# A change to a kernel

A Trainium2 kernel in Tile. Each change is traced through the code before it is run; then its result is given, and at the end why.

## The inputs

From the reference program:

~~~python
D_MODEL = 1024
BATCH = 1
SEQ = 1024
DEPTH = 1
CONV_WIDTH = D_MODEL // 2
RWKV_WIDTH = D_MODEL - CONV_WIDTH
RWKV_HEAD = 64
RWKV_HEADS = RWKV_WIDTH // RWKV_HEAD
CONV_K = 31
DECAY_LORA = 64
A_LORA = 64
GATE_LORA = 160
D_FF = 2816
FFN_CONV_K = 3
N_RWKV_IN = 3 * RWKV_WIDTH + DECAY_LORA + A_LORA + GATE_LORA
N_IN = 2 * CONV_WIDTH + N_RWKV_IN
RWKV_SPLITS = (RWKV_WIDTH, 2 * RWKV_WIDTH, 3 * RWKV_WIDTH,
               3 * RWKV_WIDTH + DECAY_LORA, 3 * RWKV_WIDTH + DECAY_LORA + A_LORA)
RMS_EPS = 1e-6
LN_EPS = 1e-5
LNX_EPS = 64e-5
kernel_name = 'hymba_conformer_rwkv7_convffn_adaln'
_drawn_inputs = setup_inputs
def setup_inputs(seed: int = 0) -> dict:
    key = jax.random.key(seed)
    ks = jax.random.split(key, 32)
    L = DEPTH
    nrm = lambda k, shape, s: jax.random.normal(k, shape, jnp.float32) * s
    return {
        'x': nrm(ks[0], (BATCH, SEQ, D_MODEL), 1.0),
        'c': nrm(ks[1], (BATCH, D_MODEL), 1.0),
        'ada_w': nrm(ks[2], (L, D_MODEL, 6 * D_MODEL), 0.5 * D_MODEL ** -0.5),
        'ada_b': nrm(ks[3], (L, 6 * D_MODEL), 0.02),
        'mix_pre_g': 1.0 + nrm(ks[4], (L, D_MODEL), 0.05),
        'mix_post_g': 1.0 + nrm(ks[5], (L, D_MODEL), 0.05),
        'w_in': nrm(ks[6], (L, D_MODEL, N_IN), D_MODEL ** -0.5),
        'conv_dw_w': nrm(ks[7], (L, CONV_K, CONV_WIDTH), CONV_K ** -0.5),
        'conv_dw_b': nrm(ks[8], (L, CONV_WIDTH), 0.02),
        'conv_ln_g': 1.0 + nrm(ks[9], (L, CONV_WIDTH), 0.05),
        'conv_ln_b': nrm(ks[10], (L, CONV_WIDTH), 0.02),
        'rwkv_mu': jax.random.uniform(ks[11], (L, N_RWKV_IN), jnp.float32),
        'w0': jax.random.uniform(ks[12], (L, RWKV_WIDTH), jnp.float32, minval=-5.0, maxval=1.0),
        'w2': nrm(ks[13], (L, DECAY_LORA, RWKV_WIDTH), 0.5 * DECAY_LORA ** -0.5),
        'a0': nrm(ks[14], (L, RWKV_WIDTH), 0.5),
        'a2': nrm(ks[15], (L, A_LORA, RWKV_WIDTH), 0.5 * A_LORA ** -0.5),
        'g2': nrm(ks[16], (L, GATE_LORA, RWKV_WIDTH), GATE_LORA ** -0.5),
        'k_k': 0.85 + nrm(ks[17], (L, RWKV_WIDTH), 0.05),
        'k_a': 1.0 + nrm(ks[18], (L, RWKV_WIDTH), 0.05),
        'r_k': nrm(ks[19], (L, RWKV_HEADS, RWKV_HEAD), 0.1),
        'lnx_g': 1.0 + nrm(ks[20], (L, RWKV_WIDTH), 0.05),
        'lnx_b': nrm(ks[21], (L, RWKV_WIDTH), 0.02),
        'w_out': nrm(ks[22], (L, D_MODEL, D_MODEL), D_MODEL ** -0.5),
        'ffn_pre_g': 1.0 + nrm(ks[23], (L, D_MODEL), 0.05),
        'ffn_post_g': 1.0 + nrm(ks[24], (L, D_MODEL), 0.05),
        'w_up': nrm(ks[25], (L, D_MODEL, 2 * D_FF), D_MODEL ** -0.5),
        'ffn_dw_w': nrm(ks[26], (L, FFN_CONV_K, 2 * D_FF), FFN_CONV_K ** -0.5),
        'ffn_dw_b': nrm(ks[27], (L, 2 * D_FF), 0.02),
        'w_down': nrm(ks[28], (L, D_FF, D_MODEL), D_FF ** -0.5),
    }
def setup_inputs(seed=0):
    import zlib
    import numpy as np
    out = dict(_drawn_inputs(seed))
    spreads = {}
    factors = {'mix_pre_g': 2.736,
     'mix_post_g': 3.394,
     'conv_dw_b': 7.297,
     'conv_ln_g': 15.844,
     'conv_ln_b': 38.348,
     'w2': 4.748,
     'k_k': 34.796,
     'k_a': 4.057,
     'lnx_g': 19.837,
     'lnx_b': 52.64,
     'ffn_pre_g': 2.963,
     'ffn_post_g': 4.189,
     'ffn_dw_b': 7.504}
    for name, (base, spread) in spreads.items():
        noise = np.random.default_rng([zlib.crc32(name.encode()), seed]).standard_normal(out[name].shape)
        drawn = base * np.exp(spread * noise) if base else spread * noise
        out[name] = __import__('jax').numpy.asarray(drawn.astype(out[name].dtype))
    for name, factor in factors.items():
        out[name] = (out[name] * factor).astype(out[name].dtype)
    return out
~~~

## The kernel

This version passes the check below. Parts that the changes do not touch are left out, as marked.

~~~python
import math
import numpy as np
import concourse.bass as bass
import concourse.tile as tile
from concourse import mybir
F32 = mybir.dt.float32
F32R = mybir.dt.float32r
AF = mybir.ActivationFunctionType
ALU = mybir.AluOpType
PSUM = bass.MemoryType.PSUM
DRAM = bass.MemoryType.DRAM
P = 128
D = 1024
T = 1024
HT = 512
NK = D // P
QT = HT // 2
CW = 512
NQ = 7
NFF = 2816
NU = NFF // P
NM = 2 * NU
KC = 31
DEC = math.exp(-0.5)
# ... lines 25 to 33 left out
NPV = _n
# ... lines 35 to 40 left out
NCC = _m
# ... lines 42 to 56 left out
def build(nc, tc, I, O):
    V, S, G, TE = nc.vector, nc.scalar, nc.gpsimd, nc.tensor
    cp = tc.alloc_tile_pool(name="const", bufs=1)
    wp = tc.alloc_tile_pool(name="w", bufs=3)
    dr = tc.alloc_tile_pool(name="dr", bufs=1, space=DRAM)
    hp = tc.alloc_tile_pool(name="hp", bufs=8)
    x0p = tc.alloc_tile_pool(name="x0p", bufs=1)
    def slot(pool, tag, name, n=HT, bufs=1, dt=F32):
        return pool.tile([P, n], dt, name=f"{tag}_{name}", tag=tag, bufs=bufs)
    x0 = [slot(x0p, "x", f"0_{k}", bufs=8) for k in range(NK)]
    pv = cp.tile([P, NPV], F32, name="pv")
    cst = cp.tile([P, NCC], F32, name="cst")
    w2a2 = cp.tile([P, 512], F32, name="w2a2")
# ... lines 70 to 77 left out
    def col(name, j=0, n=1):
        o = _cols[name] + j
        return pv[:, o:o + n]
    def cc(name, n):
        return cst[:, _cc[name]:_cc[name] + n]
    ident, bones, cblk = (cc(n, 128) for n in ("ident", "bones", "cblk"))
    nmean = cc("nmean", 1).broadcast_to([P, P])
    m_a, m_mq, m_off = cc("m_mq", 64), cc("m_mq", 65)[:, 1:], cc("m_off", 64)
    ones, hind = cc("ones", 1), cc("hind", 2)
    EPS_RMS, EPS_LN, EPS_LNX = 1e-6, 1e-5, 64e-5
    small = cp.tile([P, 6], F32, name="small")
# ... lines 89 to 91 left out
    om = cp.tile([P, 15], F32, name="om")
    V.tensor_scalar(om, col("mu", 0, 15), -1.0, 1.0, ALU.mult, ALU.add)
    V.tensor_scalar(oka, col("k_a", 0, 4), -0.5, 1.0, ALU.mult, ALU.add)
    mod = cp.tile([P, 48], F32, name="mod")
    sc = cp.tile([P, 8], F32, name="sc")
    V.tensor_scalar(sc, col("c", 0, 8), 0.5, None, ALU.mult)
    th = mod[:, 0:8]
    S.activation(th, sc, AF.Tanh, bias=ZERO)
    V.scalar_tensor_tensor(sc, th, 1.0, sc, ALU.add, ALU.mult)
    for name, j, n in (("w0", 0, 4), ("a0", 0, 4), ("k_a", 0, 4), ("conv_w", 0, 4 * KC),
                       ("ln_g", 0, 4), ("ln_b", 0, 4), ("ffn_w", 0, 3 * NU), ("ffn_b", 0, NU)):
        V.tensor_scalar(col(name, j, n), col(name, j, n), 0.5, None, ALU.mult)
    carry_q = cp.tile([P, 15], F32, name="carry_q")
    carry_z = cp.tile([P, NM, 2], F32, name="carry_z")
    ps_pool = tc.alloc_tile_pool(name="ps", bufs=1, space=PSUM)
    def bank(name, tag="s", bufs={"m": 2, "s": 1, "w": 2, "c": 1, "y": 1, "v": 1}):
        return ps_pool.tile([P, 512], F32, name=name, tag=tag, bufs=bufs[tag])
    def weight(src, name, n=512, pool=wp, bufs=3, e=G):
        w = slot(pool, "w", name, n, bufs)
        nc.sync.dma_start(w, src)
        hi = slot(pool, "wh", name, n, bufs, F32R)
        S.copy(hi, w)
        lo = slot(pool, "wl", name, n, bufs, F32R)
        e.tensor_tensor(lo, w, hi.bitcast(F32), ALU.subtract)
        return hi, lo
    spare, rate = iter(()), 1
    def project(ps, src, x, name, n=P, k0=0, k1=None, *args):
        K = len(x)
        for k0 in range(k0, k1 or K, 4):
            kn = min(4, K - k0)
            wh, wl = weight(src[:, k0 * n:(k0 + kn) * n], f"{name}_{k0}", kn * n, *args)
            for _ in range(rate):
                next(spare, None)
            for k in range(k0, k0 + kn):
                o = slice((k - k0) * n, (k - k0 + 1) * n)
                xh, xl = x[k]
                TE.matmul(ps, wh[:, o], xh, start=k == 0, stop=False)
                TE.matmul(ps, wh[:, o], xl, start=False, stop=False)
                TE.matmul(ps, wl[:, o], xh, start=False, stop=k == K - 1)
    def rstd(acc, name, rhs, nh, scale, epsv, guard=None, tag="x", b="m"):
        cps = bank(f"c_{name}", b)
        accs = acc if isinstance(acc, list) else [acc]
        n = 4 * nh * len(accs)
        for i in range(4 * len(accs)):
            TE.matmul(cps[:, i * nh:(i + 1) * nh], accs[i // 4][:, i % 4 * P:(i % 4 + 1) * P], rhs, start=True, stop=True)
        return rstd_of(cps, name, n, scale, epsv, guard, tag)
    def rstd_of(cps, name, n, scale, epsv, guard=None, tag="x"):
        r = cp.tile([P, n], F32, name=f"r_{name}", tag=f"rs{tag}", bufs=1 if n > 8 else 2)
        x = cp.tile([P, n], F32, name=f"rx_{name}", tag=f"rx{tag}", bufs=1)
        if guard is None:
            V.tensor_scalar(x, cps[:, :n], scale, epsv, ALU.mult, ALU.add)
        else:
            V.tensor_scalar(x, cps[:, :n], scale, guard * guard, ALU.mult, ALU.max)
        G.tensor_tensor(r, x, MHALF.broadcast_to([P, n]), ALU.pow)
        return r
    class Squares:
        def __init__(self, name, K, b):
            self.name, self.K, self.k, self.ps = name, K, 0, bank(f"c_{name}", b)
        def add(self, sq):
            for i in range(4):
                TE.matmul(self.ps[:, i:i + 1], sq[:, i * P:(i + 1) * P], ones, start=self.k == 0 and i == 0,
                          stop=self.k == self.K - 1 and i == 3, skip_group_check=True)
            self.k += 1
        def rstd(self):
            return rstd_of(self.ps, self.name, 4, 1.0 / D, EPS_RMS)
    def bcast(r, name, nh, rx=None, b="m"):
        rb = bank(f"rb_{name}", b)
        if nh > 1:
            rx = rx.rearrange("p (a j) -> p a j", a=4)
            S.copy(rx.rearrange("p a (h j) -> p (a h) j", h=nh), r.unsqueeze(2).broadcast_to([P, 4 * nh, P // nh]))
        for tt in range(4):
            lt = rx[:, tt] if nh > 1 else r[:, tt:tt + 1].broadcast_to([P, P])
            TE.matmul(rb[:, tt * P:(tt + 1) * P], lt, ident, start=True, stop=True)
        return rb
    def h_slot(name, dt=F32R):
        return slot(hp, "hl", name, HT, 9, dt)
    def modulate(x, g, b, name, e=None):
        hh = slot(hp, "hh", name, HT, 8, F32R)
        S.activation(x, x, AF.Identity, scale=g, bias=b)
        S.copy(hh, x)
        hl = h_slot(name)
        (e or G).tensor_tensor(hl, x, hh.bitcast(F32), ALU.subtract)
        return hh, hl
    def scaled(x, rb, g, b, name, vector):
        V.scalar_tensor_tensor(x, x, g, rb, ALU.mult, ALU.mult)
        hh, hl = slot(hp, "hh", name, HT, 8, F32R), None
        if vector:
            S.activation(hh, x, AF.Identity, bias=b)
            hl = h_slot(name)
            V.scalar_tensor_tensor(hl, x, b, hh.bitcast(F32), ALU.add, ALU.subtract)
        else:
            S.activation(x, x, AF.Identity, bias=b)
            S.copy(hh, x)
            hl = h_slot(name)
            G.tensor_tensor(hl, x, hh.bitcast(F32), ALU.subtract)
        return hh, hl
    def load_h(src, name):
        x = h_slot(f"x{name}", F32)
        nc.sync.dma_start(x, src)
        return x
    with first():
        sums = Squares("x0", 8, "m")
        for k in range(8):
            sq = slot(x0p, "sq", f"0{k}", bufs=3)
            S.activation(sq, x0[k], AF.Square, bias=ZERO)
            sums.add(sq)
        rb = bcast(sums.rstd(), "x0", 1)
    gm = mod[:, 8:16]
    def ada_cols(j, src, name, pool, tag, bufs, apool, atag, b="m", share=()):
        acc = slot(apool, atag, name, bufs=2 if share else 1)
        accs = [acc]
        for k in range(NK):
            w = slot(pool, tag, f"ad{name}_{k}", bufs=bufs)
            nc.sync.dma_start(w, src[k])
            if k % 8 in share:
                t = slot(apool, atag + "s", f"{name}_{k}", bufs=4)
                S.activation(t, w, AF.Identity, scale=sc[:, k:k + 1], bias=ZERO)
                if len(accs) == 1:
                    accs.append(t)
                else:
                    G.tensor_tensor(accs[1], accs[1], t, ALU.add)
            elif k == 0:
                V.tensor_scalar(acc, w, sc[:, 0:1], None, ALU.mult)
            else:
                V.scalar_tensor_tensor(acc, w, sc[:, k:k + 1], acc, ALU.mult, ALU.add)
            yield
        ps = bank(f"adr{name}", b)
        if share:
            V.tensor_tensor(acc, acc, accs[1], ALU.add)
        for m in range(4):
            TE.matmul(ps[:, m:m + 1], acc[:, m * P:(m + 1) * P], ones, start=True, stop=True)
        V.tensor_tensor(mod[:, j:j + 4], ps[:, 0:4], col("ada_b", j, 4), ALU.add)
    def ada_rest(groups, slab, ahead, last, b):
        todo = [(g, z, k) for g in groups for z in range(2) for k in range(NK)]
        tiles = {}
        def fetch(i):
            if i < len(todo):
                g, z, k = todo[i]
                tiles[i] = slab(i, f"adb{g}{z}_{k}")
                nc.sync.dma_start(tiles[i], I["ada2"][g, z, k])
        for i in range(ahead):
            fetch(i)
        for i, (g, z, k) in enumerate(todo):
            fetch(i + ahead)
            w, name = tiles.pop(i), f"b{g}{z}"
            if k == 0:
                acc = bank(f"ad{name}", b)
                V.tensor_scalar(acc, w, sc[:, 0:1], None, ALU.mult)
            else:
                o = last(name) if k == NK - 1 else acc
                V.scalar_tensor_tensor(o, w, sc[:, k:k + 1], acc, ALU.mult, ALU.add)
            if k == NK - 1:
                j = 16 + 8 * g + 4 * z
                ps = bank(f"adr{name}")
                for m in range(4):
                    TE.matmul(ps[:, m:m + 1], o[:, m * P:(m + 1) * P], ones, start=True, stop=True)
                V.tensor_tensor(mod[:, j:j + 4], ps[:, 0:4], col("ada_b", j, 4), ALU.add)
            yield
    h = [None] * NK
    started = {}
    def start(z):
        for part in (1, 0):
            j = part * 8 + 4 * z
            for _ in ada_cols(j, I["ada1"][part, z], f"a{part}{z}", x0p, "aw", 16, x0p, "aa", share=(2, 5)):
                pass
            if part == 1:
                V.scalar_tensor_tensor(gm[:, 4 * z:4 * z + 4], mod[:, j:j + 4], 1.0, col("mix_pre_g", 4 * z, 4), ALU.add, ALU.mult)
        for k in range(4 * z, 4 * z + 4):
            i = V.tensor_tensor(x0[k], x0[k], rb, ALU.mult)
            if z:
                tc.keep_in_program_order(i)
        for k in range(4 * z, 4 * z + 4):
            h[k] = modulate(x0[k], gm[:, k:k + 1], mod[:, k:k + 1], f"0_{k}", (V, G)[k % 2])
    with first():
        start(0)
    for i, (m, tag) in enumerate(zip((8, 10, 11, 12, 13, 14), "svwwcy")):
        started[m] = bank(f"p_first{m}", tag)
        project(started[m], I["w_in"][m], h, f"first{m}", P, 0, 4, x0p, 6, (G, V)[i % 2])
    nc.sync.dma_start(w2a2, I["w2a2"])
    with first():
        start(1)
    x0p.release()
    cv = tc.alloc_tile_pool(name="cv", bufs=1, side="right")
    rw = tc.alloc_tile_pool(name="rw", bufs=1, reuse_waits="tile")
    wk = tc.alloc_tile_pool(name="wk", bufs=1, reuse_waits="tile")
    tmp_pool = [rw]
    filler = [iter(())]
    def tmp(name, n=HT, dt=F32):
        return tmp_pool[0].tile([P, HT + 2], dt, name=f"q_{name}", tag="q", bufs=NQ)[:, :n]
    H0, H1 = slice(0, 64), slice(64, 128)
    HS = ((H0, 0), (H1, 1))
    mixed = [[dr.tile([P, HT], F32, name=f"mx{half}_{k}") for k in range(8)] for half in range(2)]
    sd = [dr.tile([2, 4, 8, 64, 64], F32, name=f"sd{i}") for i in range(2)]
    def in_tile(h, m, name, n=P):
        k0 = 4 if m in started else 0
        ps = started.pop(m) if k0 else bank(f"p_{name}", "m")
        project(ps[:n], I["w_in"][m] if n == P else I["w_inl"], h, name, n, k0)
        return ps
    def shifted(ps, half, j, out, n=P):
        q = tmp(f"s{half}_{j}", HT + 1)
        if half == 0:
            G.memset(q[:n, 0:1], 0.0)
        else:
            G.tensor_copy(q[:n, 0:1], carry_q[:n, j:j + 1])
        S.activation(q[:n, 1:], ps[:n], AF.Identity, scale=col("mu", j)[:n], bias=ZERO[:n])
        outs = out if isinstance(out, list) else [out]
        w = HT // len(outs)
        for i, o in enumerate(outs):
            V.scalar_tensor_tensor(o, ps[:n, i * w:(i + 1) * w], om[:n, j:j + 1], q[:n, i * w:(i + 1) * w], ALU.mult, ALU.add)
        if half == 0:
            G.tensor_copy(carry_q[:n, j:j + 1], q[:n, HT:HT + 1])
        next(filler[0], None)
    ud = [[dr.tile([P, HT], F32, name=f"u{half}_{ct}") for ct in range(4)] for half in range(2)]
    def glu(h, half, ct):
        pg = in_tile(h, 2 * ct + 1, f"ug{half}_{ct}")
        sg = tmp(f"sg{half}_{ct}")
        S.activation(sg, pg, AF.Tanh, scale=0.5, bias=ZERO)
        pu = in_tile(h, 2 * ct, f"u{half}_{ct}")
        u = tmp(f"u{half}_{ct}")
        V.scalar_tensor_tensor(u, sg, 1.0, pu, ALU.add, ALU.mult)
        nc.sync.dma_start(ud[half][ct], u)
        next(filler[0], None)
    def conv(half, accs, taps):
        cw = lambda ct, k: col("conv_w", ct * KC + k)
        def load(ct):
            u = slot(cv, "cu3" if ct == 3 else "cu", f"{half}_{ct}", 30 + HT)
            if half == 0:
                G.memset(u[:, 0:30], 0.0)
            else:
                nc.sync.dma_start(u[:, 0:30], ud[0][ct][:, HT - 30:])
            nc.sync.dma_start(u[:, 30:], ud[half][ct])
            accs[ct] = slot(cv, f"cacc{ct}", f"{half}_{ct}")
            return u
        def vector():
            for ct in range(3):
                u, acc = load(ct), bank(f"cv{half}_{ct}", "v")
                yield V.tensor_scalar(acc, u[:, 0:HT], cw(ct, 0), col("conv_b", ct), ALU.mult, ALU.add)
                for k in range(1, KC):
                    o = accs[ct] if k == KC - 1 else acc
                    yield V.scalar_tensor_tensor(o, u[:, k:k + HT], cw(ct, k), acc, ALU.mult, ALU.add)
        def scalar():
            u, acc = load(3), accs[3]
            yield S.activation(acc, u[:, 0:HT], AF.Identity, scale=cw(3, 0), bias=col("conv_b", 3))
            for k in range(1, KC):
                t = slot(cv, "ctmp", f"{half}_{k}", bufs=2)
                i = S.activation(t, u[:, k:k + HT], AF.Identity, scale=cw(3, k), bias=ZERO)
                G.tensor_tensor(acc, acc, t, ALU.add)
                yield i
        v, s = vector(), scalar()
        n = 0
        while n < 3 * KC:
            for j in range(taps):
                i = next(v, None)
                if i is not None and j == 0:
                    tc.keep_in_program_order(i)
                if n % 3 == 0:
                    i = next(s, None)
                    if i is not None:
                        tc.keep_in_program_order(i)
                n += 1
            yield
    def conv_norm(accs, half, b):
        s = slot(cv, "cu", f"s{half}", 30 + HT)[:, :HT]
        V.tensor_tensor(s, accs[0], accs[1], ALU.add)
        V.tensor_tensor(s, s, accs[2], ALU.add)
        V.tensor_tensor(s, s, accs[3], ALU.add)
        mean = bank(f"cm{half}", b)
        TE.matmul(mean, nmean, s, start=True, stop=True)
        s2 = slot(cv, "cu3", f"s2{half}", 30 + HT)[:, :HT]
        for ct in range(4):
            V.tensor_tensor(accs[ct], accs[ct], mean, ALU.add)
            sq = s2 if ct == 0 else slot(cv, "ctmp", f"sq{half}_{ct}", bufs=2)
            S.activation(sq, accs[ct], AF.Square, bias=ZERO)
            if ct:
                G.tensor_tensor(s2, s2, sq, ALU.add)
        rb = bcast(rstd(s2, f"cv{half}", ones, 1, 1.0 / CW, EPS_LN, tag="c", b=b), f"cv{half}", 1, b=b)
        for ct in range(4):
            V.tensor_tensor(accs[ct], accs[ct], rb, ALU.mult)
            t = slot(cv, "ctmp", f"th{half}_{ct}", bufs=2)
            S.activation(t, accs[ct], AF.Tanh, scale=col("ln_g", ct), bias=col("ln_b", ct))
            S.activation(accs[ct], accs[ct], AF.Identity, scale=col("ln_g", ct), bias=col("ln_b", ct))
            V.scalar_tensor_tensor(accs[ct], t, 1.0, accs[ct], ALU.add, ALU.mult)
            nc.sync.dma_start(mixed[half][ct], accs[ct])
    def lora(h, half):
        la = rw.tile([P, HT], F32, name=f"la{half}", tag="la", bufs=2)
        shifted(in_tile(h, 8, f"la{half}"), half, 12, la)
        S.activation(la[:64], la[:64], AF.Tanh, bias=ZERO[:64])
        return la
    def split_in(x, hh, hl):
        S.copy(hh, x)
        V.tensor_tensor(hl, x, hh.bitcast(F32), ALU.subtract)
        return hh, hl
    def split3(t, x, low):
        S.copy(t, x)
        V.tensor_tensor(t[low], x[low], t[low].bitcast(F32), ALU.subtract)
    gated = [[dr.tile([P, HT], F32, name=f"gt{half}_{p}") for p in range(4)] for half in range(2)]
    def gate_in(h, half):
        gd = tmp(f"gd{half}")
        shifted(in_tile(h, 9, f"gd{half}"), half, 13, gd)
        S.activation(gd, gd, AF.Tanh, scale=0.5, bias=ZERO)
        V.tensor_scalar(gd, gd, 0.5, 0.5, ALU.mult, ALU.add)
        gh, gl = split_in(gd, tmp(f"gh{half}", dt=F32R), tmp(f"gl{half}", dt=F32R))
        ge = tmp(f"ge{half}")[:96]
        shifted(in_tile(h, 0, f"ge{half}", 96), half, 14, ge, 96)
        S.activation(ge, ge, AF.Tanh, scale=0.5, bias=ZERO[:96])
        V.tensor_scalar(ge, ge, 0.5, 0.5, ALU.mult, ALU.add)
        e3 = tmp(f"e3{half}", dt=F32R)[:96]
        split3(e3, ge, slice(32, 64))
        return gh, gl, e3
    def gate_out(parts, half):
        gh, gl, e3 = parts
        wh, wl = weight(I["g2a"], f"g2{half}")
        g2b = slot(wp, "w", f"g2b{half}", bufs=3)[:96]
# ... lines 405 to 407 left out
        for p in range(4):
            gb = bank(f"gt{half}{p}", "m")
            o = slice(p * P, (p + 1) * P)
            TE.matmul(gb, wh[:, o], gh, start=True, stop=False)
            TE.matmul(gb, wh[:, o], gl, start=False, stop=False)
            TE.matmul(gb, wl[:, o], gh, start=False, stop=False)
            TE.matmul(gb, w3[:, o], e3, start=False, stop=True)
            t = tmp(f"gt{half}_{p}")
            S.copy(t, gb)
            nc.sync.dma_start(gated[half][p], t)
    v3 = lambda t: t.rearrange("p (c t) -> p c t", c=8)
    flat = lambda t: t.rearrange("p i t -> p (i t)")
    bmask = lambda m, r, k: m[r].unsqueeze(1).broadcast_to([m[r].shape[0], k, 64])
    def shared_slot(tag, name):
        return slot(cv, tag, name).rearrange("p (i t) -> p i t", i=2)
    def v_tiles(half):
        new = lambda q, g: rw.tile([P, 2, QT], F32, name=f"v{2 * half + q}{g}", tag="v", bufs=5)
        t = {(q, g): new(q, g) for q, g in ((0, 0), (0, 1), (1, 0), (1, 1))}
        return [[t[q, g] for q in range(2)] for g in range(2)]
    def in_group(h, half, g, v):
        def new(x, q):
            if half == 0 and g == q == 1:
                return shared_slot({"k": "cacc1", "r": "cacc3"}[x], f"{x}{half}{g}")
            return rw.tile([P, 2, QT], F32, name=f"{x}{2 * half + q}{g}", tag=x, bufs=3)
        kvr = [[new("k", q) for q in range(2)], v, [new("r", q) for q in range(2)]]
        for i in range(2):
            p = 2 * g + i
            for x in range(3):
                shifted(in_tile(h, 10 + 3 * p + x, f"{'kvr'[x]}{half}{p}"), half, (4, 8, 0)[x] + p, [t[:, i] for t in kvr[x]])
        return kvr
    kvd = [[dr.tile([P, 2, 2, QT], F32, name=f"{x}d{g}") for x in "kvr"] for g in range(2)]
    def group_out(h, g):
        for i in range(2):
            p = 2 * g + i
            for x in range(3):
                t = tmp(f"{'kvr'[x]}1{p}")
                shifted(in_tile(h, 10 + 3 * p + x, f"{'kvr'[x]}1{p}"), 1, (4, 8, 0)[x] + p, t)
                nc.sync.dma_start(kvd[g][x][:, :, i], t.rearrange("p (q t) -> p q t", q=2))
    def group_back(q, g):
        kvr = []
        for x in range(3):
            t = rw.tile([P, 2, QT], F32, name=f"{'kvr'[x]}{q}{g}", tag="kvr"[x], bufs=(3, 5, 3)[x])
            nc.sync.dma_start(t, kvd[g][x][:, q % 2])
            kvr.append({q % 2: t})
        return kvr
    class Group:
        pass
    def prep(q, g, kvr, la, pcs, sa):
        s = Group()
# ... lines 457 to 461 left out
        las = la[:, (q % 2) * QT:(q % 2 + 1) * QT]
        pw, pa = bank(f"w{n}"), bank(f"a{n}")
        cs = slot(rw, "einv", f"cs{n}")
        a_ = slot(rw, "a", n)
        for p, o in pairs:
            for ps, r in ((pw, H0), (pa, H1)):
                TE.matmul(ps[:, o], w2a2[r, p * P:(p + 1) * P], las[r], start=True, stop=True)
        for p, o in pairs:
            S.activation(cs[:, o], pw[:, o], AF.Tanh, scale=0.5, bias=col("w0", p))
        for p, o in pairs:
            S.activation(a_[:, o], pa[:, o], AF.Tanh, scale=0.5, bias=col("a0", p))
        for c in range(8):
            V.tensor_tensor_scan(v3(cs)[:, c], ones.broadcast_to([P, 64]), v3(cs)[:, c], 0.0, ALU.add, ALU.add)
        ep = rw.tile([P, 8, 65], F32, name=f"ep{n}", tag="ep", bufs=1)
        G.memset(ep[:, :, 0:1], 1.0)
        S.activation(ep[:, :, 1:65], v3(cs), AF.Exp, scale=-DEC / 2, bias=ZERO)
        einv = cs
        S.activation(einv, cs, AF.Exp, scale=DEC / 2, bias=ZERO)
# ... lines 480 to 492 left out
        two = lambda name, sh: [wk.tile([P, 4] + sh, F32, name=f"{name}{x}{n}", tag=f"{name}{x}", bufs=3 + x) for x in range(2)]
        s.rkp, s.mq, s.bkt = rkp, mq, bkt = two("rkp", [3, 64]), two("mq", [2, 64]), two("bkt", [P])
        part = lambda t, x: t.rearrange("p (i x c t) -> p x i c t", i=2, x=2, c=2)[:, x]
        pic = lambda t: t.rearrange("p (i c) t -> p i c t", i=2)
        half = lambda t, x: t.rearrange("p (i x c) t -> p x i c t", i=2, x=2)[:, x]
        bk = wk.tile([P, 8, 2, 64], F32, name=f"bk{n}", tag="bk", bufs=2)
# ... lines 499 to 502 left out
        for r, hh in HS:
            V.tensor_tensor(bk[r, :, 1 - hh, :], v3(k)[r], v3(einv)[r], ALU.mult)
        V.scalar_tensor_tensor(a_, a_, 1.0, kkn, ALU.add, ALU.mult)
        for r, hh in HS:
# ... lines 507 to 509 left out
        ps = bank(f"bo{n}")
        TE.matmul(ps, bones, r_, start=True, stop=True)
        bv = slot(rw, "t", f"bv{n}", bufs=2)
        V.tensor_tensor(bv, ps, v, ALU.mult)
        s.bv = dr.tile([P, HT], F32, name=f"bvd{n}", tag="bvd", bufs=4)
        nc.sync.dma_start(s.bv, bv)
        s.at = at = wk.tile([P, 8, 64], F32, name=f"at{n}", tag="at", bufs=4)
# ... lines 517 to 526 left out
        for r, hh in HS:
# ... lines 528 to 537 left out
    def inverse(q, sa, sdg):
        ab = wk.tile([P, 272], F32, name=f"ab{q}", tag="rsb", bufs=1)
# ... lines 540 to 543 left out
        dp = wk.tile([P, 528], F32, name=f"dm{q}", tag="dm", bufs=1)
# ... lines 545 to 547 left out
        def blocks(t, n):
            v = t.rearrange("p (b x) -> p b x", x=17 * n)[:, :, 0:16 * n]
            return v.rearrange("p b (s t) -> p b s t", t=16)[:, :, :, 0:n]
# ... lines 551 to 558 left out
        for n in (4, 8):
# ... lines 560 to 562 left out
            for x in range(2):
# ... lines 564 to 571 left out
                if x == 0:
                    y = dp[:, 272:272 + j * n * n].rearrange("p (j r c) -> p j r c", j=j, r=n)
                o = d2[:, :, n:2 * n, 0:n] if x else y
                V.tensor_reduce(out=o, in_=t, op=ALU.add, axis=mybir.AxisListType.X)
        V.tensor_copy(dm[1].rearrange("p s t -> p t s"), dm[0])
# ... lines 577 to 580 left out
    def merge(gs, sdg):
        for s in gs:
            s.dd = dd = wk.tile([P, 2, 8, 64], F32, name=f"dd{s.n}", tag="bk", bufs=2)
# ... lines 584 to 586 left out
        for s in gs:
            pb = bank(f"pt{s.n}", "w").rearrange("p (c t) -> p c t", c=8)
            for c in range(8):
                for r, hh in HS:
                    TE.matmul(pb[r, c], s.at[r, c], s.dd[r, 0, c], start=True, stop=True)
            S.copy(s.dd[:, 0], pb)
        for st in range(3):
            for s in gs:
                hb = bank(f"hn{s.n}_{st}", "w").rearrange("p (c t) -> p c t", c=8)
                for c in range(8):
                    for r, hh in HS:
                        TE.matmul(hb[r, c], s.dd[r, 0, c], s.at[r, c] if st else s.dd[r, 1, c], start=True, stop=True)
                V.tensor_tensor(s.at, hb, s.dd[:, 1], ALU.add)
        for s in gs:
            s.wt = s.at
    def values(q, c, gs):
        uv = wk.tile([P, 4, 2, 64], F32, name=f"uv{q}_{c}", tag="uv", bufs=2)
        vb = bank(f"vb{q}_{c}", "w")[:, 0:256].rearrange("p (j i) -> p j i", j=4)
        for s in gs:
            for i in range(2):
                t = s.v[:, i * QT + c * 64:i * QT + (c + 1) * 64]
                TE.matmul(vb[H1, 2 * s.g + i], t[H0], cblk[H0, 0:64], start=True, stop=True)
                TE.matmul(vb[H0, 2 * s.g + i], t[H1], cblk[H1, 64:128], start=True, stop=True)
        for r, x in ((H1, 0), (H0, 1)):
            S.copy(uv[r, :, x, :], vb[r])
        return uv
    def chain(q, gs, pcs, zv):
        if zv is None:
            zv = wk.tile([P, 4, 2, 64], F32, name="zv0", tag="zv", bufs=2)
            for r, hh in HS:
                V.memset(zv[r, :, hh, :], 0.0)
        ys = rw.tile([P, 4, QT], F32, name=f"ys{q}", tag="ys", bufs=1)
        nx = values(q, 0, gs)
        for c in range(4):
            uv = nx
            for r, x in ((H1, 0), (H0, 1)):
                S.copy(zv[r, :, x, :], uv[r, :, x, :])
            last = q == 3 and c == 3
            if not last:
                zn = wk.tile([P, 4, 2, 64], F32, name=f"zv{q}_{c}", tag="zv", bufs=2)
# ... lines 627 to 629 left out
            jobs = [(s, 2 * s.g + i, i * 4 + c, i * 2 + c % 2) for s in gs for i in range(2)]
            cb = bank(f"ch{q}_{c}", "c").rearrange("p (x i t) -> p x i t", x=2, i=4)
            yb = bank(f"y{q}_{c}", "y").rearrange("p (x i t) -> p x i t", x=2, i=4)
            rs = wk.tile([P, 272], F32, name=f"rs{q}_{c}", tag="rsb", bufs=1)[:, 0:256].rearrange("p (i t) -> p i t", i=4)
            for s, j, ci, d in jobs:
                for r, hh in HS:
                    TE.matmul(cb[r, 0, j], s.rkp[x][:, d, 1 + hh, :], zv[:, j, hh, :], start=True, stop=True)
            V.tensor_copy(rs[H0], cb[H0, 0])
            S.copy(rs[H1], cb[H1, 0])
            for s, j, ci, d in jobs:
                for r, hh in HS:
                    TE.matmul(cb[r, 1, j], s.wt[r, ci], rs[r, j], start=True, stop=True)
            if c < 3:
                nx = values(q, c + 1, gs)
            V.tensor_copy(uv[H0, :, 0, :], cb[H0, 1])
            S.copy(uv[H1, :, 1, :], cb[H1, 1])
            if not last:
                for s, j, ci, d in jobs:
                    for r, hh in HS:
                        TE.matmul(yb[r, 0, j], s.bkt[x][:, d, r], uv[:, j, hh, :], start=True, stop=True)
                for r, hh in HS:
                    V.tensor_tensor(zn[r, :, hh, :], yb[r, 0], zn[r, :, hh, :], ALU.add)
            for s, j, ci, d in jobs:
                for r, hh in HS:
                    TE.matmul(yb[r, 1, j], uv[:, j, hh, :], s.mq[x][:, d, hh, :], start=j == 0, stop=False, skip_group_check=True)
            for s, j, ci, d in jobs:
                for r, hh in HS:
                    TE.matmul(yb[r, 1, j], zv[r, j, hh, :], s.rkp[x][r, d, 0, :], start=False, stop=j == 3, skip_group_check=True)
            S.copy(ys[:, :, c * 64:(c + 1) * 64], yb[:, 1])
            if not last:
                zv = zn
        return ys, zv
    def finish(q, gs, ys):
        half, t0 = q // 2, (q % 2) * QT
        ys = [flat(ys[:, 2 * s.g:2 * s.g + 2]) for s in gs]
        sq = [slot(rw, "t", f"ysq{s.n}", bufs=2) for s in gs]
        for y, t in zip(ys, sq):
            S.activation(t, y, AF.Square, bias=ZERO)
        rs = rstd(sq, f"y{q}", hind, 2, 1.0 / 64, EPS_LNX, tag="y", b="s")
        for g, (s, y) in enumerate(zip(gs, ys)):
            n = s.n
            rb = bcast(rs[:, 8 * g:8 * g + 8], f"y{n}", 2, slot(rw, "t", f"yx{n}", bufs=2), "s")
            V.tensor_tensor(y, y, rb, ALU.mult)
        for s, y in zip(gs, ys):
            n = s.n
            bv = slot(rw, "t", f"bvl{n}", bufs=2)
            nc.sync.dma_start(bv, s.bv)
            gt = slot(rw, "t", f"gtl{n}", bufs=2)
            for i in range(2):
                p, o = 2 * s.g + i, slice(i * QT, (i + 1) * QT)
                nc.sync.dma_start(gt[:, o], gated[half][p][:, t0:t0 + QT])
                V.scalar_tensor_tensor(y[:, o], y[:, o], col("lnx_g", p), bv[:, o], ALU.mult, ALU.add)
                V.scalar_tensor_tensor(y[:, o], y[:, o], col("lnx_b", p), gt[:, o], ALU.add, ALU.mult)
                nc.sync.dma_start(mixed[half][4 + p][:, t0:t0 + QT], y[:, o])
    x1d = [[dr.tile([P, HT], F32, name=f"x1{half}_{k}") for k in range(8)] for half in range(2)]
    gpm, gf, gpf = mod[:, 16:24], mod[:, 32:40], mod[:, 40:48]
    def gains():
        V.tensor_tensor(gpm, mod[:, 16:24], col("mix_post_g", 0, 8), ALU.mult)
        V.scalar_tensor_tensor(gf, mod[:, 32:40], 1.0, col("ffn_pre_g", 0, 8), ALU.add, ALU.mult)
    def mix_in(half):
        xs = [load_h(mixed[half][k], f"o{half}{k}") for k in range(8)]
        return [split_in(x, slot(hp, "hh", f"o{half}{k}", HT, 8, F32R), h_slot(f"o{half}{k}")) for k, x in enumerate(xs)]
    def acts_in(j):
        x = slot(fa, "ax", f"{j}", bufs=3)
        nc.sync.dma_start(x, ad[j])
        return split_in(x, slot(fa, "ah", f"0_{j}", HT, NU, F32R), slot(fa, "al", f"0_{j}", HT, NU, F32R))
    md = [[dr.tile([P, HT], F32, name=f"md{half}_{m}") for m in range(8)] for half in range(2)]
    def square(sums, x):
        sq = tmp(f"sq{sums.name}{sums.k}")
        S.activation(sq, x, AF.Square, bias=ZERO)
        sums.add(sq)
    def x_rstd(half):
        acc = cp.tile([P, 8], F32, name=f"xacc{half}")
        for z in range(2):
            for tt in range(4):
                x = tmp(f"xs{half}_{z}{tt}")
                nc.sync.dma_start(x, I["xR"][tt, :, z])
                S.activation(x, x, AF.Square, bias=ZERO, accum_out=acc[:, 4 * z + tt:4 * z + tt + 1])
        x = cp.tile([P, 4], F32, name=f"rx_x{half}")
        r = cp.tile([P, 4], F32, name=f"r_x{half}")
        V.tensor_tensor(x, acc[:, 0:4], acc[:, 4:8], ALU.add)
        V.tensor_scalar(x, x, 1.0 / D, EPS_RMS, ALU.mult, ALU.add)
        G.tensor_tensor(r, x, MHALF.broadcast_to([P, 4]), ALU.pow)
        return r
    def out_proj(half, ins):
        sums = Squares(f"m{half}", 8, "v")
        for m in range(8):
            ps = bank(f"o{half}{m}", "m")
            project(ps, I["w_out"][m], ins, f"o{half}{m}")
            t = tmp(f"m{half}_{m}")
            S.copy(t, ps)
            nc.sync.dma_start(md[half][m], t)
            square(sums, t)
        return sums
    def channel_in(half, sums, b):
        rb = bcast(sums.rstd(), f"m{half}", 1, b=b)
        sums = Squares(f"f{half}", 8, "v")
        ts = [load_h(md[half][k], f"f{half}_{k}") for k in range(8)]
        xs = []
        for k in range(8):
            while len(xs) < min(k + 4, 8):
                xs.append(tmp(f"xr{half}_{len(xs)}"))
                nc.sync.dma_start(xs[-1], I["xT"][half, len(xs) - 1])
            t = ts[k]
            V.scalar_tensor_tensor(t, t, gpm[:, k:k + 1], rb, ALU.mult, ALU.mult)
            (V, G)[half == 0 and k % 2].tensor_tensor(t, t, xs[k], ALU.add)
            nc.sync.dma_start(x1d[half][k], t)
            square(sums, t)
        rb = bcast(sums.rstd(), f"f{half}", 1, b=b)
        return [scaled(t, rb, gf[:, k:k + 1], mod[:, 24 + k:25 + k], f"f{half}_{k}", k % 2 == 0) for k, t in enumerate(ts)]
    def up_tile(h, half, m):
        ps = bank(f"up{half}{m}", "m")
        project(ps, I["w_up"][m], h, f"up{half}{m}")
        a = tmp(f"za{half}_{m}")
        fw = lambda k: col("ffn_w", 3 * m + k)
        S.activation(a, ps, AF.Identity, scale=fw(2), bias=col("ffn_b", m))
        V.scalar_tensor_tensor(a[:, 2:], ps[:, 0:HT - 2], fw(0), a[:, 2:], ALU.mult, ALU.add)
        if half:
            G.tensor_tensor(a[:, 0:2], a[:, 0:2], carry_z[:, m], ALU.add)
        else:
            S.copy(carry_z[:, m], ps[:, HT - 2:])
        V.scalar_tensor_tensor(a[:, 1:], ps[:, 0:HT - 1], fw(1), a[:, 1:], ALU.mult, ALU.add)
        next(filler[0], None)
        return a
    def edges():
        fw = col("ffn_w", 0, 3 * NM).rearrange("p (m k) -> p m k", k=3)
        t = tmp("edge", NM)
        V.tensor_tensor(t, carry_z[:, :, 1], fw[:, :, 1], ALU.mult)
        for k in range(2):
            V.tensor_tensor(carry_z[:, :, k], carry_z[:, :, k], fw[:, :, 0], ALU.mult)
        V.tensor_tensor(carry_z[:, :, 0], carry_z[:, :, 0], t, ALU.add)
    ad = [dr.tile([P, HT], F32, name=f"act{j}") for j in range(NU)]
    def up(h, half, at=lambda j: None):
        acts = []
        for j in range(NU):
            at(j)
            g_ = up_tile(h, half, j)
            t = tmp(f"th{half}_{j}")
            S.activation(t, g_, AF.Tanh, bias=ZERO)
            V.scalar_tensor_tensor(g_, t, 1.0, g_, ALU.add, ALU.mult)
            v_ = up_tile(h, half, NU + j)
            V.tensor_tensor(g_, g_, v_, ALU.mult)
            if half == 0:
                nc.sync.dma_start(ad[j], g_)
            else:
                ah = slot(fa, "ah", f"{half}_{j}", HT, NU, F32R)
                al = slot(fa, "al", f"{half}_{j}", HT, NU, F32R)
                S.copy(ah, g_)
                V.tensor_tensor(al, g_, ah.bitcast(F32), ALU.subtract)
                acts.append((ah, al))
        return acts
    def down(acts, half):
        fs, xs = [], []
        acc = slot(mo, "xa", f"d{half}")
        for m in range(8):
            ps = bank(f"d{half}{m}", "m")
            project(ps, I["w_down"][m], acts, f"dn{half}{m}")
            t = slot(mo, "mo", f"f{half}_{m}", bufs=8)
            sq = acc if m == 0 else tmp(f"sqd{half}{m}")
            S.activation(sq, ps, AF.Square, bias=ZERO)
            V.tensor_scalar(t, ps, gpf[:, m:m + 1], None, ALU.mult)
            if m:
                V.tensor_tensor(acc, acc, sq, ALU.add)
            fs.append(t)
            xs.append(slot(fa, "x1", f"{half}_{m}", bufs=8))
            nc.sync.dma_start(xs[-1], x1d[half][m])
        rb = bcast(rstd(acc, f"d{half}", ones, 1, 1.0 / D, EPS_RMS, b="s"), f"d{half}", 1, b="s")
        rs = slot(fa, "rs", f"{half}")
        S.copy(rs, rb)
        for k in range(8):
            e = G if k % 3 == 2 else V
            e.tensor_tensor(fs[k], fs[k], rs if e is G else rb, ALU.mult)
            e.tensor_tensor(fs[k], fs[k], xs[k], ALU.add)
            nc.sync.dma_start(O["out"][half, k], fs[k])
    sas = [dr.tile([4, 8, 64, 64], F32, name=f"sa{i}") for i in range(2)]
    def unit(q, kvrs, la, before=None):
        pcs = wk.tile([P, 4, 4], F32, name=f"pc{q}", tag="pc", bufs=2)
        gs = [prep(q, g, kvrs[g], la, pcs, sas[q % 2]) for g in range(2)]
        inverse(q, sas[q % 2], sd[q % 2])
        if before:
            with first():
                finish(q - 1, *before)
        merge(gs, sd[q % 2])
        return gs, pcs
    la = lora(h, 0)
    vt = v_tiles(0)
    kvrs = [in_group(h, 0, 0, vt[0])]
    ctags = ("ctmp", "cu", "ctmp", "cu3", "cacc0")
    spare = ada_rest(range(3), lambda i, n: slot(cv, ctags[i % 5], n, 30 + HT if ctags[i % 5][:2] == "cu" else HT,
                                                 2 if ctags[i % 5] == "ctmp" else 1)[:, :HT],
                     4, lambda n: slot(cv, "cacc2", n), "v")
    kvrs.append(in_group(h, 0, 1, vt[1]))
    zero = tmp("zero", HT)
    V.memset(zero, 0.0)
    for i in range(2):
# ... lines 825 to 829 left out
    with first():
        u0 = unit(0, kvrs, la)
        ys, zv = chain(0, *u0, None)
    rate = 2
    for ct in range(4):
# ... lines 835 to 837 left out
    with first():
        u1 = unit(1, kvrs, la, (u0[0], ys))
        ys, zv = chain(1, *u1, zv)
    xs = [load_h(I["xT"][1, k], f"1_{k}") for k in range(NK)]
    rb = bcast(rx1, "x1", 1)
    h = [scaled(x, rb, gm[:, k:k + 1], mod[:, k:k + 1], f"1_{k}", k % 2 == 0) for k, x in enumerate(xs)]
    for _ in spare:
        pass
    accs = [None] * 4
    rate = 1
    filler[0] = conv(0, accs, 8)
# ... lines 849 to 853 left out
    for ct in range(4):
# ... lines 855 to 857 left out
    for _ in filler[0]:
# ... lines 859 to 863 left out
        acc = out_proj(0, mix_in(0))
# ... lines 865 to 870 left out
    accs = [None] * 4
    filler[0] = conv(1, accs, 3)
    def between(j):
        nonlocal spare
        if j == 8:
            spare = ada_rest((3,), lambda i, n: slot(rw, "k", n, bufs=3), 2, lambda n: slot(cv, "cacc2", n), "c")
        if j == 18:
            conv_norm(accs, 1, "s")
# ... lines 879 to 884 left out
    mo = tc.alloc_tile_pool(name="mo", bufs=1, side="right", reuse_waits="tile")
    fa = tc.alloc_tile_pool(name="fa", bufs=1, reuse_waits="tile")
    tmp_pool[0] = fa
    acc = out_proj(1, oin)
# ... lines 889 to 895 left out
def layout(inp):
# ... lines 897 to 900 left out
    mu = np.concatenate([vec(mu[:1664 + 128]), np.pad(np.tile(mu[1792:], 3), (0, 32)).reshape(P, 1)], 1)
# ... lines 902 to 921 left out
    ada1, ada2 = am[:2], am[2:]
    return {
        "pv": c(pv), "cst": constants(),
        "w2a2": c(np.concatenate([a["w2"][0], a["a2"][0]], 0)),
        "g2a": c(a["g2"][0][:128]), "g2b": np.tile(a["g2"][0][128:], (3, 1)),
# ... lines 927 to 931 left out
def kernel(**inputs):
    import concourse.bacc as bacc
    from concourse.bass_utils import run_bass_kernel_spmd
    arrays = layout(inputs)
    nc = bacc.Bacc("TRN2", target_bir_lowering=False, num_devices=1)
    I = {n: nc.dram_tensor(n, a.shape, mybir.dt.from_np(a.dtype), kind="ExternalInput").ap() for n, a in arrays.items()}
    O = {"out": nc.dram_tensor("out", (2, 8, P, HT), F32, kind="ExternalOutput").ap()}
    with tile.TileContext(nc, schedule_with_timeline_sim=True) as tc:
        build(nc, tc, I, O)
    r = run_bass_kernel_spmd(nc, [arrays], core_ids=[0])
    o = np.asarray(r.results[0]["out"])
    return np.ascontiguousarray(o.transpose(0, 3, 1, 2).reshape(1, T, D))
~~~

## The check

Each version is built for the chip and then run in the instruction-level simulator with its race detector on. The run must end, and the outputs must be finite and agree with the reference within bounds. A version can fail by a data race, a semaphore race, a deadlock, NaN or inf, wrong values, a read of memory that it has not written, or a refusal by the build. The simulator fills memory that was never written with NaN and refuses most reads of bytes that still belong to an earlier tile. Tile gives a tile its slot at its first write; tiles of one tag take their slots in the order in which the code first writes them, while other ready work may be reordered; a deadlock over slots is found when the kernel is built.

## Change 1, to the kernel above

~~~diff
--- before.py
+++ after.py
@@ -197,29 +197,30 @@
             sums.add(sq)
         rb = bcast(sums.rstd(), "x0", 1)
     gm = mod[:, 8:16]
-    def ada_cols(j, src, name, pool, tag, bufs, apool, atag, b="m", share=()):
-        acc = slot(apool, atag, name, bufs=2 if share else 1)
-        accs = [acc]
-        for k in range(NK):
-            w = slot(pool, tag, f"ad{name}_{k}", bufs=bufs)
+    def ada_cols(j, src, name, direct, share):
+        ps = bank(f"adr{name}")
+        accs = {}
+        for n, k in enumerate((*direct, *(k for k in range(NK) if k not in direct))):
+            w = slot(x0p, "aw", f"ad{name}_{k}", bufs=16)
             nc.sync.dma_start(w, src[k])
-            if k % 8 in share:
-                t = slot(apool, atag + "s", f"{name}_{k}", bufs=4)
+            if k in direct:
+                for m in range(4):
+                    TE.matmul(ps[:, m:m + 1], w[:, m * P:(m + 1) * P], sc[:, k:k + 1], start=n == m == 0, stop=False, skip_group_check=True)
+            elif k in share:
+                t = slot(x0p, "aas", f"{name}_{k}", bufs=4)
                 S.activation(t, w, AF.Identity, scale=sc[:, k:k + 1], bias=ZERO)
-                if len(accs) == 1:
-                    accs.append(t)
+                if S in accs:
+                    G.tensor_tensor(accs[S], accs[S], t, ALU.add)
                 else:
-                    G.tensor_tensor(accs[1], accs[1], t, ALU.add)
-            elif k == 0:
-                V.tensor_scalar(acc, w, sc[:, 0:1], None, ALU.mult)
+                    accs[S] = t
+            elif V not in accs:
+                accs[V] = slot(x0p, "aa", name)
+                V.tensor_scalar(accs[V], w, sc[:, k:k + 1], None, ALU.mult)
             else:
-                V.scalar_tensor_tensor(acc, w, sc[:, k:k + 1], acc, ALU.mult, ALU.add)
-            yield
-        ps = bank(f"adr{name}", b)
-        if share:
-            V.tensor_tensor(acc, acc, accs[1], ALU.add)
-        for m in range(4):
-            TE.matmul(ps[:, m:m + 1], acc[:, m * P:(m + 1) * P], ones, start=True, stop=True)
+                V.scalar_tensor_tensor(accs[V], w, sc[:, k:k + 1], accs[V], ALU.mult, ALU.add)
+        for e, acc in accs.items():
+            for m in range(4):
+                TE.matmul(ps[:, m:m + 1], acc[:, m * P:(m + 1) * P], ones, start=False, stop=e is V and m == 3, skip_group_check=True)
         V.tensor_tensor(mod[:, j:j + 4], ps[:, 0:4], col("ada_b", j, 4), ALU.add)
     def ada_rest(groups, slab, ahead, last, b):
         todo = [(g, z, k) for g in groups for z in range(2) for k in range(NK)]
@@ -252,8 +253,7 @@
     def start(z):
         for part in (1, 0):
             j = part * 8 + 4 * z
-            for _ in ada_cols(j, I["ada1"][part, z], f"a{part}{z}", x0p, "aw", 16, x0p, "aa", share=(2, 5)):
-                pass
+            ada_cols(j, I["ada1"][part, z], f"a{part}{z}", (0, 1, 2), (3,))
             if part == 1:
                 V.scalar_tensor_tensor(gm[:, 4 * z:4 * z + 4], mod[:, j:j + 4], 1.0, col("mix_pre_g", 4 * z, 4), ALU.add, ALU.mult)
         for k in range(4 * z, 4 * z + 4):
~~~

### Trace

1. Hunks, in order.
 - Hunk 1, `ada_cols`: the signature loses `pool, tag, bufs, apool, atag, b` and gains `direct`. The PSUM tile is taken at the top as `bank(f"adr{name}")`, formerly `bank(f"adr{name}", b)` with `b="m"`. The loop order becomes `direct` first, then the rest. Direct slabs go straight through `TE.matmul` with `sc[:, k:k+1]` as moving operand. Tags touched: `aw` (16), `aas` (4), and `aa`, now with the default of 1 slot instead of 2. Partial sums are held in a dict keyed by engine, and all go into one PSUM group. The closing `V.tensor_tensor(acc, acc, accs[1], ALU.add)` is gone, and so is `yield`.
 - Hunk 2, `start`: a plain call with `(0, 1, 2), (3,)`.

2. Loop order and values. The enumerate sequence is k = 0, 1, 2, then 3, 4, 5, 6, 7, with n = 0..7. k = 0, 1, 2 take the direct branch. k = 3 takes the share branch: `S in accs` is false, so `accs[S] = t`. k = 4 is the first V slab: `accs[V] = slot(x0p, "aa", name)` and a `tensor_scalar` write. k = 5, 6, 7 accumulate into it. Is the sum the same? The Trainium skill's TensorE page gives a matmul as `lhsT.T @ rhs`. So direct gives the sum over partitions of w[p, col]·sc[p, k], and the other path gives the sum over p of acc[p, col]·1, with acc already scaled. All eight slabs enter once. The dict order is S, V, so the last matmul is V with m = 3 and carries `stop`. The arithmetic holds.

3. Accumulate flags. Does `start=n == m == 0` lose partial sums? It is true only at n = 0, m = 0. That matmul writes column 0 on 128 partitions and clears the bits of the whole bank over four quadrants. At n = 0, m = 1 to 3 have no start, find the bits clear and overwrite. At n = 1 and 2, and for both accumulators, the bits are set and the matmuls add. No other group starts in this bank while the tile lives, and every later matmul passes `start=False`. This is the `first_mm`-once idiom that the skill's PSUM page describes, and the columns are disjoint. The flags are right.

4. Operands. `w[:, m*P:(m+1)*P]` is a [128, 128] F32 SBUF operand, `sc[:, k:k+1]` is [128, 1] F32 in SBUF, and the output is [128, 1] F32 in PSUM. Both inputs have the same dtype. `sc` is written by `V.scalar_tensor_tensor(sc, th, 1.0, sc, ALU.add, ALU.mult)` before any call, and Tile orders the read after it. Legal.

5. SBUF tags in `x0p`. `aw` has 16 slots and 32 slabs are fetched. Slab 16 waits for one of the 16 slabs of `a10` and `a00` to be read and freed. `aas` gets one tile per call, four in all, in 4 slots. `aa` has one slot. The `a00` accumulator's first write waits for the four matmuls that read the `a10` accumulator. Those need V's chain for `a10`, which is earlier work, so no cycle comes from these tags by themselves. Space goes down by one 2 KiB slot per partition.

6. The PSUM tag. Which tag does `bank(f"adr{name}")` use? The definition is `def bank(name, tag="s", bufs={"m": 2, "s": 1, ...})`, so the tile now carries tag `s`, which has one slot. Before, it carried `m`, with two slots, one of them held by `rb` of `x0` for as long as `start(1)` needs it. The four tiles `adra10`, `adra00`, `adra11`, `adra01` have therefore moved to `s`. Who else has `s` here?

7. Users of `s` in the order of first writes in the code:
 - `start(0)`: `adra10`, then `adra00`. Each is read by `V.tensor_tensor(mod[:, j:j + 4], ps[:, 0:4], ...)` and released. The second waits for the first. Fine.
 - Then `for i, (m, tag) in enumerate(zip((8, 10, 11, 12, 13, 14), "svwwcy"))`: trip 0 has m = 8, tag `s`, so `started[8] = bank("p_first8", "s")`. Its `project(..., 0, 4, ...)` covers k = 0..3, needing only h[0..3] from `start(0)`. It takes the only `s` slot once `adra00` is released. The middle trips take `v`, `w`, `w`, `c`, and the last takes `y`.
 - Then `start(1)`: `adra11`, then `adra01`, tag `s`.

8. When is `p_first8` released? Its last accessors come in `lora`: `shifted(in_tile(h, 8, ...), half, 12, la)`. There `in_tile` sees `m in started`, sets `k0 = 4`, pops the tile and runs `project(ps[:n], I["w_in"][m], h, name, n, 4)`, which unpacks `x[k]` for k = 4..7. After those twelve matmuls the ScalarE activation and V's `scalar_tensor_tensor` in `shifted` read the bank. Only then can the slot go free.

9. Where do h[4..7] come from? `start(1)`: `h[k] = modulate(x0[k], gm[:, k:k + 1], mod[:, k:k + 1], ...)` for k = 4..7. `gm[:, 4:8]` is computed from `mod[:, 12:16]`, which `V.tensor_tensor(mod[:, j:j + 4], ps[:, 0:4], ...)` writes with j = 12 out of `adra11`. `mod[:, 4:8]` comes from `adra01` in the same way.

10. The circle: `adra11`'s first write (the direct matmul n = 0, m = 0) needs the `s` slot. The slot is held by `p_first8` until the readers in `shifted`. Those readers follow matmuls on h[4..7], which need `adra11`. Can anything open it? A second `s` slot: no, `"s": 1`. Another order of first writes: tiles of one tag are first written in the order in which the code writes them, and `p_first8` stands before `start(1)`. The `with first():` around `start(1)` has its definition left out. Its name suggests priority, but priority does not alter the order of first writes within a tag. The old code escaped because the `adr` tiles took the `m` slot not held by `rb`, and no `started` bank carries `m`. So the circle is closed.

11. Remaining places. The dict keys `S` and `V` are engine objects bound once in `build`, so the lookups are consistent. `ada_rest` has its own `bank(f"adr{name}")` on `s`, unchanged; it runs after `lora` has popped `started[8]`, so its use does not clash. The tag `m` now has only `sums` and `rb` in this stretch. In the changed lines no engine other than TensorE writes the bank, and V's read is ordered by Tile. The dropped final add of two accumulators is replaced by the S and V matmuls, so no wait is lost.

12. Weighing. The values, flags, operands and SBUF slots hold. The fault is the default tag: `adra11` waits for a slot whose release depends on `adra11` itself. It is present on every schedule that keeps first-write order, and it concerns slots, so it is expected to be met when the kernel is built, before any value is computed. The forecast is a deadlock over the single `s` bank.

Verdict before the run: it deadlocks (chance of passing: 5 in 100).

### Result

The version deadlocked.

~~~text
DeadlockException: Deadlock detected!
Tile ctmp_adb00_5_860 (needed by I-861, InstDMACopy from kernel.py::232) is waiting for a slot of tag 'ctmp' of pool 'cv' (bufs=2); all of that tag's slots are held by ctmp_adb00_0_830, ctmp_adb00_2_834.
Tile cu_adb00_6_888 (needed by I-889, InstDMACopy from kernel.py::232) is waiting for a slot of tag 'cu' of pool 'cv' (bufs=1); all of that tag's slots are held by cu_adb00_1_832.
Tile cu3_adb01_0_937 (needed by I-938, InstDMACopy from kernel.py::232) is waiting for a slot of tag 'cu3' of pool 'cv' (bufs=1); all of that tag's slots are held by cu3_adb00_3_836.
Tile cacc0_adb01_1_958 (needed by I-959, InstDMACopy from kernel.py::232) is waiting for a slot of tag 'cacc0' of pool 'cv' (bufs=1); all of that tag's slots are held by cacc0_adb00_4_838.
Tile w_r01_0_777 (needed by I-778, InstDMACopy from kernel.py::111) is waiting for a slot of tag 'w' of pool 'w' (bufs=3); all of that tag's slots are held by w_k01_4_728, w_r00_4_704, w_v01_4_752.
Tile wh_r00_4_706 (needed by I-707, InstTensorCopy from kernel.py::113) is waiting for a slot of tag 'wh' of pool 'w' (bufs=3); all of that tag's slots are held by wh_k00_4_658, wh_la0_4_626, wh_v00_4_682.
Tile aa_a01_473 (needed by I-474, InstTensorScalarPtr from kernel.py::218) is waiting for a slot of tag 'aa' of pool 'x0p' (bufs=1); all of that tag's slots are held by aa_a11_427.
Tile adra11_402 (needed by I-405, InstMatmult from kernel.py::208) is waiting for a slot of tag 's' of pool 'ps' (bufs=1); all of that tag's slots are held by p_first8_287.
Tile adb00_840 (needed by I-841, InstTensorScalarPtr from kernel.py::240) is waiting for a slot of tag 'v' of pool 'ps' (bufs=1); all of that tag's slots are held by p_first10_306.
If the tiles on a line above must be live at the same time, raise bufs= for their tag or give some of them another tag.
  line 939, in kernel: with tile.TileContext(nc, schedule_with_timeline_sim=True) as tc:
~~~

## Trying a fix

Step 10 of the trace found this fault. The message's line for `adra11_402` (I-405, tag `s`, bufs=1, slot held by `p_first8_287`) is that circle. `aa_a01_473`, waiting for `aa_a11_427`, is stuck behind it. The repair returns `ada_cols` to tag `m`.

~~~diff
--- before.py
+++ after.py
@@ -199,5 +199,5 @@
     gm = mod[:, 8:16]
     def ada_cols(j, src, name, direct, share):
-        ps = bank(f"adr{name}")
+        ps = bank(f"adr{name}", "m")
         accs = {}
         for n, k in enumerate((*direct, *(k for k in range(NK) if k not in direct))):
~~~

No `started` bank uses `m`. Of its two slots `rb` holds one until `start(1)`; the other passes from the `x0` sums through the four `adr` tiles in turn, each freed by its read into `mod`. The earlier first write in `ada_cols` only waits for work already placed before it. PSUM space is unchanged. The single `aa` slot and the one-start group remain untried by a completed run, a small risk. Chance of passing: 92 in 100.

The patched version passed the check.

The run confirms that the build now ends and that the outputs agree; the patched version was not run on a chip. The patch cures the fault and keeps the whole change, the direct matmuls, the single PSUM group and the one `aa` slot included. It takes back only the move to tag `s`: the first direct matmul of the first call now waits for the read of the `x0` sums, which it would not in `s`, and that of each later call waits for the previous `adr` tile's read. The printed code shows no other place to mend.

## Why change 1 failed

The rule that decides the case comes from the check's statement: first writes within a tag follow code order. The slot counts come from `bank`. A tile that stands later in a one-slot tag therefore cannot pass an earlier holder, even when that holder's release depends on it. Before the change, `b="m"` protected these lines, since the loop over `"svwwcy"` places no `started` bank in `m`.

On a chip. The build stops while the instructions are being ordered, so no program exists and nothing reaches a chip.

The trace in hindsight. Steps 6 to 10 decided it and hold. Step 5, "no cycle comes from these tags by themselves", holds too: the patched version keeps one `aa` slot and passes. Step 10 noted that the definition of `first()` is left out; the first result settles that it does not open the cycle. The sums and flags of steps 2 and 3 were first run in the patched version, which passed with them unchanged.

To carry over. When a PSUM tile's tag changes, even through a dropped argument and a default, list every tile of the new tag in first-write order and check that the holder's last reader does not depend on the waiting tile.
